# Two conditioned transformer blocks with attention, pooling mixers and feed-forward layers

A Trainium2 kernel in Tile, and a series of changes to it. Each change is traced through the code, then its result is given.

The kernel runs two transformer blocks over 512 tokens of width 1024, held as eight `self.x` tiles, with each weight slab and the activation it multiplies split into a high and a low float32r part that `mm3` multiplies in three matmuls. In the first block the Python function `weave` interleaves the tracing of three generators: `main` (attention), `fill` (pooling mixer and output projections) and `ada` (modulation vectors in `self.mod[0]`), always resuming the one with the smallest share of its declared weight. Scores go from PSUM banks to `pe` tiles, are scaled on `nc.gpsimd` in `soft_n`, and reach the value matmuls through `soft_b` and `soft_c`. The scheduler derives data dependences from the traced order, so a read traced before a write sees the older value. Slot counts of the tags and the edges that `in_turn` adds limit what may be reordered.

## The inputs

The reference program's inputs, by name, type and shape:

~~~text
x: float32 [1, 512, 1024]
c: float32 [1, 1024]
w_ada: float32 [1, 1024, 6144]
b_ada: float32 [1, 6144]
norm1_g: float32 [1, 1024]
w_in: float32 [1, 1024, 1280]
q_norm_g: float32 [1, 64]
k_norm_g: float32 [1, 64]
w_pool: float32 [1, 4, 128, 128]
pool_scale: float32 [1, 512]
w_out: float32 [1, 1024, 1024]
norm2_g: float32 [1, 1024]
w_up: float32 [1, 1024, 5632]
conv_w: float32 [1, 3, 5632]
conv_b: float32 [1, 5632]
w_down: float32 [1, 2816, 1024]
c_2: float32 [1, 1024]
w_ada_2: float32 [1, 1024, 6144]
b_ada_2: float32 [1, 6144]
g_pre_mix_2: float32 [1, 1024]
w_in_2: float32 [1, 1024, 5704]
w_up_a_2: float32 [1, 512, 1024]
w_up_b_2: float32 [1, 512, 1024]
w_out_2: float32 [1, 1024, 1024]
g_post_mix_2: float32 [1, 1024]
g_pre_ffn_2: float32 [1, 1024]
w_ff1_2: float32 [1, 1024, 4096]
w_ff2_2: float32 [1, 4096, 1024]
g_post_ffn_2: float32 [1, 1024]
~~~

## The kernel

This version passes the check below. Parts that the changes do not touch are left out, as marked.

~~~python
import math
import numpy as np
import concourse.bass as bass
import concourse.tile as tile
from concourse import mybir
F32 = mybir.dt.float32
F32R = mybir.dt.float32r
AF = mybir.ActivationFunctionType
ALU = mybir.AluOpType
AX = mybir.AxisListType
T = 512
D = 1024
KC = 8
NTB = 4
EPS = 1e-6
NEG = -1.0e30
FAR = -3.0e38
GONE = -3.4e38
SET_SIGMOID = 2
SET_LN_EXP = 6
FF1_PIECES = ((0, 8), (8, 6), (14, 4), (18, 4))
FF2_PIECES = ((0, 8), (8, 8), (16, 8), (24, 4), (28, 4))
P1={('up',0),('wo_pool',0)}
POOL_LO = {("up", 1), ("w_up", 0), ("w_up", 1), ("qkb", 0), ("qkb", 1), ("ff1", 0), ("ff1", 1), ("w_down", 3, 1), ("wo2", 3), ("wo2", 2)}
TURN=1
TT=3
ATT_A=30000
LAG_A=2
LAG_1=2
ATT_B=24500
TOPK=45000
HEAD=12000
ADA0=15000
KP=400
ADAP=set()
ADAT=35000
MT=76000
PTM=100
UP={0}
ALL = slice(0, T)
HALVES = (slice(0, T // 2), slice(T // 2, T))
POOL_WINDOWS = (2, 4, 8, 16)
def weave(*gens):
    live = [[0.0, i, g, float(tot)] for i, (g, tot) in enumerate(gens)]
    while live:
        live.sort(key=lambda e: (e[0], e[1]))
        e = live[0]
        try:
            e[0] += next(e[2]) / e[3]
        except StopIteration:
            live.remove(e)
def slab_cols(n):
    return 256 if n > 4 else 512
def ff_plan(pieces):
    plan, done = [], 0
    end = sum(pieces[-1])
    for p, (j0, n) in enumerate(pieces):
        stop = end if p + 2 >= len(pieces) else j0 + n + 2
        plan += [("up", j) for j in range(done, stop)] + [("down", p)]
        done = stop
    return plan
def take(g, n):
    for _ in range(n):
        for c in g:
            yield c
            break
def late(g, cost):
    yield cost
    yield from g
def drain(g):
    for _ in g:
        pass
class Slabs:
# ... lines 74 to 82 left out
    def add(self, key, src, k, c):
        self.todo.append((key, src, k, c))
    def load_to(self, n):
        K = self.K
        while self.nload < min(n, len(self.todo), self.cap):
            key, src, k, c = self.todo[self.nload]
            raw = K.wraw.tile([128, 2048], F32, name="raw", tag="raw")
            K.nc.sync.dma_start(raw[:, :k * c], src)
            self.raw[self.nload] = raw
            if key[0] == "up":
                self.rawt[self.nload] = raw
            self.nload += 1
    def split_to(self, q):
        K, P = self.K, self.parts
        q = min(q, P * len(self.todo))
        while self.nsplit < q:
# ... lines 99 to 102 left out
            if p == 0:
# ... lines 104 to 109 left out
                else:
                    hi = K.whl.tile([128, 2048], F32R, name="whi", tag="whi")
                    lo = K.whl.tile([128, 2048], F32R, name="wlo", tag="wlo")
# ... lines 113 to 123 left out
    def get(self, key):
        i = self.nget
        assert self.todo[i][0] == key, (self.todo[i][0], key)
        self.split_to(self.parts * (i + 1))
        self.nget += 1
        self.cur = i
        del self.hl[i]
        return self.chunks.pop(i)
    def raw_of(self, key):
        i = self.nget
        assert self.todo[i][0] == key
        self.load_to(i + 1)
        return self.rawt[i]
    def tick(self, frac):
        self.split_to(int(self.parts * (self.cur + self.lead + frac) + 1e-6))
class Kern:
    def __init__(self, tc, io):
        self.tc, self.nc, self.io = tc, tc.nc, io
        self._lo = 0
        self.lo_cycle = ("v",)
    def lo_eng(self, i, key):
        if key in POOL_LO or key in P1:
            return self.nc.gpsimd
        return self.nc.vector if self.lo_cycle[i % len(self.lo_cycle)] == "v" else self.nc.gpsimd
    def act_load(self, idx):
        nc = self.nc
        ins = mybir.InstLoadActFuncSet(name=nc.get_next_instruction_name(), act_func_set_id=idx, ins=[], outs=[])
        nc.scalar.add_instruction(ins)
        return nc.cur_bb.bb.instructions
    def behind(self, ins, first):
        self.tc.add_manual_dep(ins, first.name,
                               mybir.DependencyInfo(mybir.DependencyClass.NoSync, mybir.DependencyReason.DATA),
                               reason="in turn")
    def table(self, idx=None):
# ... lines 158 to 160 left out
        users = [i for i in traced[n0:] if getattr(i, "func", None) in (AF.Exp, AF.Ln, AF.Sigmoid, AF.Abs)]
        if last is not None:
            for i in users:
                self.behind(i, last)
# ... lines 165 to 167 left out
        for i in users:
            self.behind(load, i)
        if not users:
            self.behind(load, [i for i in traced if i.engine == load.engine][-2])
        self.loaded = (len(nc.cur_bb.bb.instructions), load)
    def bank(self, tag, dt=F32):
        t = self.ps.tile([128, 512], dt, name="ps" + tag, tag=tag, bufs={"a": 3, "b": 3, "c": 2}[tag])
        return t
    def mm3(self, ps, lh, ll, rh, rl, start, stop, **kw):
        mm = self.nc.tensor.matmul
        mm(ps, lh, rh, start=start, stop=False, **kw)
        mm(ps, lh, rl, start=False, stop=False, **kw)
        mm(ps, ll, rh, start=False, stop=stop, **kw)
    def setup(self, ctx):
        tc, nc, io = self.tc, self.nc, self.io
        enter = ctx.enter_context
        self.const = enter(tc.tile_pool(name="const", bufs=1))
        self.main = enter(tc.tile_pool(name="main", bufs=1))
        self.wraw = enter(tc.tile_pool(name="wraw", bufs=3))
        self.whl = enter(tc.tile_pool(name="whl", bufs=2))
        self.tmp = enter(tc.tile_pool(name="tmp", bufs=2))
        self.ps = enter(tc.tile_pool(name="ps", bufs=1, space=bass.MemoryType.PSUM))
        main, const = self.main, self.const
        cols = const.tile([128, io["cols"].shape[1]], F32, name="cols")
# ... lines 192 to 197 left out
        self.x = [main.tile([128, T], F32, name=f"x{k}") for k in range(KC)]
        ones = const.tile([128, 128], F32, name="ones")
        nc.gpsimd.memset(ones, 1.0)
        self.ones = ones
        identr = const.tile([128, 128], F32R, name="identr")
# ... lines 203 to 206 left out
        nones = self.tmp.tile([128, 128], F32, name="nones", tag="ht")
        nc.gpsimd.memset(nones, -1.0)
        nonesr = const.tile([128, 128], F32R, name="nonesr")
        nc.gpsimd.tensor_copy(nonesr, nones)
        self.nones = nonesr
        ntri = const.tile([128, 128], F32R, name="ntri")
# ... lines 213 to 215 left out
        cmask = const.tile([128, 128], F32, name="cmask")
# ... lines 217 to 220 left out
        smask = const.tile([128, 384], F32R, name="smask")
        zero = self.tmp.tile([128, 384], F32, name="zero", tag="ht")
# ... lines 223 to 226 left out
        self.eps = const.tile([128, 1], F32, name="eps")
        nc.gpsimd.memset(self.eps, EPS)
        self.HH = main.tile([128, KC, T], F32R, name="HH")
        self.HL = main.tile([128, KC, T], F32R, name="HL")
        self.hh = [self.HH[:, k] for k in range(KC)]
        self.hl = [self.HL[:, k] for k in range(KC)]
        self.mod = [const.tile([128, 48], F32, name=f"mod{b}") for b in range(2)]
    def ada_vec(self, which):
        nc = self.nc
        c = self.adap.tile([128, D], F32, name="c", tag="c", bufs=1)
        sg = self.adap.tile([128, D], F32, name="sg", tag="ada", bufs=3)
        nc.sync.dma_start(c, self.io["c"][which].to_broadcast([128, D]))
        nc.scalar.activation(sg, c, AF.Sigmoid)
        nc.vector.tensor_tensor(c, c, sg, op=ALU.mult)
        self.c = c
    def ada_load(self, which, block):
        a = self.adap.tile([128, D], F32, name="ada", tag="ada", bufs=3)
        self.nc.sync.dma_start(a, self.io["w_ada"][which][block])
        return a
    def ada_dot(self, which, a, col):
        nc = self.nc
        nc.vector.scalar_tensor_tensor(a, a, 1.0, self.c, op0=ALU.mult, op1=ALU.mult,
                                       accum_out=self.mod[which][:, col:col + 1])
    def in_turn(self):
        traced = self.nc.cur_bb.bb.instructions
        ins = traced[-1]
        for i in reversed(traced[self.loaded[0]:-1]):
            if i.engine == ins.engine:
                self.behind(ins, i)
                return
    def ada_run(self, which, groups, after):
        nc = self.nc
        todo = [g * KC + m for g in groups for m in range(KC)]
        q = [self.ada_load(which, b) for b in todo[:2]]
        for i, b in enumerate(todo):
            if i + 2 < len(todo):
                q.append(self.ada_load(which, todo[i + 2]))
            a = q.pop(0)
            if which == 0 and i % 8 in ADAP:
                nc.gpsimd.tensor_tensor(a, a, self.c, op=ALU.mult)
                nc.scalar.activation(a, a, AF.Copy, accum_out=self.mod[which][:, b:b + 1])
            else:
                self.ada_dot(which, a, b)
                self.in_turn()
            if b % KC == KC - 1:
                g = b // KC
                sl = slice(g * KC, (g + 1) * KC)
                md = self.mod[which][:, sl]
                nc.vector.tensor_tensor(md, md, self.col[f"b_ada{which}"][:, sl], op=ALU.add)
                if g in after:
                    after[g]()
            yield 1100
    def gain(self, which, g, gname, name, plus_one=True):
        t = self.const.tile([128, KC], F32, name=name)
        self.nc.vector.scalar_tensor_tensor(t, self.mod[which][:, g * KC:(g + 1) * KC],
                                            1.0 if plus_one else 0.0, self.col[gname],
                                            op0=ALU.add, op1=ALU.mult)
        return t
    def stat_add(self, k, src, ts=ALL):
# ... lines 286 to 290 left out
        sq = self.tmp.tile([128, T], F32, name="sq", tag="sq")[:, :ts.stop - ts.start]
# ... lines 292 to 294 left out
    def stat_tiles(self, pool):
        self.acc = [pool.tile([128, T], F32, name=f"acc{i}") for i in range(2)]
        self.rstd = pool.tile([128, T], F32, name="rstd")
    def stat_sum(self, ts=ALL):
        st = self.bank("c")[:, :ts.stop - ts.start]
        for i in range(2):
            self.nc.tensor.matmul(st, self.ones, self.acc[i][:, ts], start=i == 0, stop=i == 1)
        return st
    def stat_end(self, ts=ALL):
        return self.rstd_of(self.stat_sum(ts), ts=ts)
    def rsqrt(self, r, u, t, between=None, src=None):
# ... lines 306 to 310 left out
        nc.scalar.activation(r, r, AF.Exp, scale=-0.5)
        if between is not None:
            between()
        nc.vector.tensor_tensor(t, r, r, op=ALU.mult)
        nc.vector.scalar_tensor_tensor(t, t, -0.5, u, op0=ALU.mult, op1=ALU.mult)
        nc.vector.scalar_tensor_tensor(r, t, 1.5, r, op0=ALU.add, op1=ALU.mult)
    def rstd_of(self, st, between=None, ts=ALL):
        nc = self.nc
        n = ts.stop - ts.start
        r = self.rstd[:, ts]
        u = self.tmp.tile([128, T], F32, name="var", tag="ht")[:, :n]
        t = self.tmp.tile([128, T], F32, name="nwt", tag="ht")[:, :n]
        nc.vector.tensor_scalar(u, st, 1.0 / D, EPS, op0=ALU.mult, op1=ALU.add)
        self.rsqrt(r, u, t, between, st)
        return r
    def h_chunk(self, k, rstd, gs, sh, between=None, ts=ALL):
        nc = self.nc
        t = self.tmp.tile([128, T], F32, name="ht", tag="ht")[:, :ts.stop - ts.start]
        nc.vector.scalar_tensor_tensor(t, self.x[k][:, ts], gs, rstd, op0=ALU.mult, op1=ALU.mult)
        hi, lo = self.hh[k][:, ts], self.hl[k][:, ts]
        nc.scalar.activation(hi, t, AF.Identity, bias=sh)
        if between is not None:
            between()
        nc.vector.scalar_tensor_tensor(lo, t, sh, hi.bitcast(F32), op0=ALU.add, op1=ALU.subtract)
        return self.hh[k], self.hl[k]
    def block(self, ps, w, c0, act, ks, width=128):
        wh, wl = w
        n = len(ks)
        for i, (kw, ka) in enumerate(ks):
            ah, al = act[ka]
            self.mm3(ps, wh[kw][:, c0:c0 + width], wl[kw][:, c0:c0 + width], ah, al, i == 0, i == n - 1)
            yield 650
    def halves(self, ws, act, ks, use, then):
        def mm(m, ps, ts, i):
            (wh, wl), c0 = ws[m]
            kw, ka = ks[i]
            ah, al = act[ka]
            self.mm3(ps, wh[kw][:, c0:c0 + 128], wl[kw][:, c0:c0 + 128], ah[:, ts], al[:, ts],
                     m % 2 == 0 and i == 0, i == len(ks) - 1, skip_group_check=True)
        for ts in HALVES:
            for m0 in range(0, KC, 4):
# ... lines 352 to 359 left out
                for m in range(4):
                    if not outer:
                        for i in range(len(ks)):
                            mm(m0 + m, ps[m], ts, i)
# ... lines 364 to 368 left out
    def qkv(self, pool):
        nc, io = self.nc, self.io
        gs = self.const.tile([128, KC], F32, name="gs1")
        sh = self.const.tile([128, KC], F32, name="sh1")
        b1 = self.const.tile([128, KC], F32, name="b1")
        self.wp = pool.tile([128, 4, 128], F32, name="wpr")
        self.band = pool.tile([128, 4, 160], F32, name="band")
        self.rq = pool.tile([128, 2, NTB, 64], F32, name="rq")
        self.rk = pool.tile([128, 2, NTB, 2, 64], F32, name="rk")
        gq = pool.tile([128, 2, 2, 64], F32, name="gqk", tag="pe", bufs=4)
# ... lines 379 to 381 left out
        def load(i):
            k = i % KC
            po, tag, bufs = places[i % 7]
            ada[i] = po.tile([128, D], F32, name="sada", tag=tag, bufs=bufs)
# ... lines 386 to 399 left out
            if i < KC:
                nc.sync.dma_start(self.x[k], io["x"][k])
                if k % 2 == 0:
                    t = (pool.tile([128, 2048], F32, name="wq", tag=("pu", "kT")[k // 2]) if k < 4 else
                         self.wraw.tile([128, 2048], F32, name="raw", tag="raw"))
                    raw[k], raw[k + 1] = t[:, :768], t[:, 768:1536]
                nc.sync.dma_start(raw[k], io["w_qkv"][k])
        def split(k):
            if k % 2 == 0:
                t = [self.whl.tile([128, 2048], F32R, name="w" + n, tag="w" + n) for n in ("hi", "lo")]
                whl[k], whl[k + 1] = [[u[:, c:c + 768] for u in t] for c in (0, 768)]
            hi, lo = whl[k]
            nc.scalar.copy(hi, raw[k])
            (nc.gpsimd if k else nc.vector).tensor_tensor(lo, raw[k], hi.bitcast(F32), op=ALU.subtract)
# ... lines 414 to 419 left out
        acc = pool.tile([128, T], F32, name="acc", tag="pe", bufs=4)
        self.brow = pool.tile([128, 768], F32, name="brow")
        self.rs1 = self.const.tile([128, NTB], F32, name="rs1")
        def prod(k):
            hi, lo = self.h[k]
            rh, rl = whl[k]
            for tb in range(NTB):
# ... lines 427 to 429 left out
                self.mm3(kv[tb // 2][:, (tb % 2) * 256:(tb % 2) * 256 + 256], hi[:, ts], lo[:, ts],
                         rh[:, 512:], rl[:, 512:], start=k == 0 and tb % 2 == 0, stop=k == KC - 1,
                         skip_group_check=True)
        for k in range(KC):
            load(k + 6)
            kk = slice(k, k + 1)
            self.ada_dot(0, ada.pop(k), KC + k)
            nc.vector.scalar_tensor_tensor(gs[:, kk], self.mod[0][:, KC + k:KC + k + 1], b1[:, kk],
                                           self.col["norm1_g"][:, kk], op0=ALU.add, op1=ALU.mult)
# ... lines 439 to 443 left out
            sq = self.tmp.tile([128, T], F32, name="sq", tag="sq") if k else acc
# ... lines 445 to 451 left out
        for tb in range(NTB):
            nc.tensor.matmul(st[:, tb:tb + 1], acc[:, tb * 128:(tb + 1) * 128], self.ones[:, :1], start=True,
                             stop=True)
        prod(KC - 1)
        rows = self.brow, pool.tile([128, 768], F32, name="brow1", tag="hst", bufs=2)
        def shift(k):
            if k < 2:
                load(k + 14)
            kk = slice(k, k + 1)
            self.ada_dot(0, ada.pop(KC + k), k)
            nc.vector.tensor_tensor(sh[:, kk], self.mod[0][:, kk], self.col["b_ada0"][:, kk], op=ALU.add)
            if k == 0:
# ... lines 464 to 468 left out
            else:
                t = pool.tile([128, 768], F32, name="brow2", tag="hst", bufs=2)
# ... lines 471 to 473 left out
        su = self.tmp.tile([128, 2, NTB], F32, name="su1", tag="ht")
# ... lines 475 to 491 left out
    def add_rows(self):
        nc = self.nc
        ps = [self.bank("c") for _ in range(2)]
        nc.tensor.matmul(ps[1][:, :256], self.ones, self.brow[:, 512:], start=True, stop=True)
        nc.tensor.matmul(ps[0], self.ones, self.brow[:, :512], start=True, stop=True)
        for x, c in ((self.kf, 0), (self.v1, 128)):
            nc.vector.tensor_tensor(x, x, ps[1][:, None, c:c + 128].to_broadcast([128, NTB, 128]), op=ALU.add)
        nc.scalar.copy(self.brow[:, :512], ps[0])
# ... lines 500 to 508 left out
    def head_norm_rope(self, pool, x, cos, sin, eng):
        nc = self.nc
        sq = self.tmp.tile([128, T], F32, name="hsq", tag="sq")
        sv = sq.rearrange("p (a b) -> p a b", b=64)
        nc.scalar.activation(sv, x, AF.Square)
        ss = pool.tile([128, 8], F32, name="hss", tag="hss", bufs=2)
        su = pool.tile([128, 2, 8], F32, name="hsu", tag="hsu", bufs=2)
# ... lines 516 to 527 left out
    def k_prep(self, pool):
# ... lines 529 to 534 left out
        st = [pool.tile([128, 8, 2, 64], F32R, name="hst", tag="hst", bufs=2) for _ in range(2)]
# ... lines 536 to 548 left out
    def q_prep(self, pool, tb):
# ... lines 550 to 557 left out
        st = pool.tile([128, 8, 2, 64], F32R, name="hst", tag="hst", bufs=2)
        nc.scalar.copy(st[:, :, 0], qf)
        nc.vector.tensor_tensor(st[:, :, 1], qf, st[:, :, 0].bitcast(F32), op=ALU.subtract)
        qT = self.qT[tb] = pool.tile([128, 8, 128], F32R, name="qT", tag="qT", bufs=2)
# ... lines 562 to 568 left out
    def u_pool(self, pool):
        nc, io = self.nc, self.io
        wp, band = self.wp, self.band
        u = pool.tile([128, NTB, 512], F32, name="pu", tag="pu")
        ur = pool.tile([128, T], F32, name="ur", tag="pe", bufs=4)
        for s in range(2):
            raw = self.W.raw_of(("up", s))
            wh, wl = self.W.get(("up", s))
            for half in range(2):
                ps = self.bank("a")
                for i in range(2):
                    ts = slice((2 * half + i) * 128, (2 * half + i + 1) * 128)
                    for k in range(KC):
                        hh, hl = self.h[k]
                        self.mm3(ps[:, i * 256:(i + 1) * 256], hh[:, ts], hl[:, ts], wh[k], wl[k],
                                 i == 0 and k == 0, k == KC - 1, skip_group_check=True)
                        if k % 2:
                            yield 650
# ... lines 587 to 598 left out
        ps = self.bank("a")
        nc.tensor.matmul(ps, self.ones, ur, start=True, stop=True)
        nc.scalar.copy(ur, ps)
        for tb in range(NTB):
# ... lines 603 to 606 left out
        for g in range(4):
            lo, hi = POOL_WINDOWS[g] // 2 - 1, POOL_WINDOWS[g] // 2
            ps = self.bank("a")
            for tb in range(NTB):
# ... lines 611 to 617 left out
                for a, b, c in cuts:
                    nc.tensor.matmul(ps[:, a:b], u[:, tb, g * 128:(g + 1) * 128], band[:, g, c:c + b - a],
                                     start=a == 0, stop=tb == 3, skip_group_check=True)
                yield 300
            pm = self.tmp.tile([128, T], F32, name="pm", tag="ht")
            nc.scalar.copy(pm, ps)
            if last is not None:
                self.pool_out(wp, *last)
                yield 850
# ... lines 627 to 629 left out
    def pool_out(self, wp, g, pm):
        nc = self.nc
        ps = self.bank("a")
        nc.tensor.matmul(ps, wp[:, g], pm, start=True, stop=True)
        hi, lo = self.hh[4 + g], self.hl[4 + g]
        scale = self.col["pool_scale"][:, g:g + 1]
        nc.scalar.activation(hi, ps, AF.Copy, scale=scale)
        nc.vector.scalar_tensor_tensor(lo, ps, scale, hi.bitcast(F32), op0=ALU.mult, op1=ALU.subtract)
    def soft_a(self, pool, lhsT, rhs, W, Wn, mask, scale):
# ... lines 639 to 642 left out
        e = pool.tile([128, T], F32, name="pe", tag="pe", bufs=4)
        st = pool.tile([128, 4], F32, name="pst", tag="pst", bufs=6)
        if mask is None:
            nc.vector.tensor_reduce(st[:, 1:2], ps[:, :W], axis=AX.X, op=ALU.max, negate=True)
            if scale != 1.0:
                nc.vector.tensor_scalar(st[:, 1:2], st[:, 1:2], scale, None, op0=ALU.mult)
# ... lines 649 to 657 left out
    def soft_n(self, e, st, W):
        nc = self.nc
        nc.vector.reciprocal(st[:, 3:4], st[:, 2:3])
        nc.gpsimd.tensor_scalar(e[:, :W], e[:, :W], st[:, 3:4], 1.0, op0=ALU.mult, op1=ALU.mult)
    def soft_b(self, e, W, pT, hh):
# ... lines 663 to 668 left out
        self.alt = getattr(self, "alt", 0) + 1
        if self.alt % PTM if self.alt < 33 else self.alt % 2:
            nc.scalar.copy(dst, ps[:, :W])
        else:
            nc.vector.tensor_copy(dst, ps[:, :W])
    def soft_c(self, out, pT, first, nb, vs):
        nc = self.nc
        for j in range(nb):
            for hh in range(2):
                nc.tensor.matmul(out[64 * hh:64 * hh + 64], vs(j, hh), pT[:, hh, j],
                                 start=first and j == 0, stop=j == nb - 1,
                                 tile_position=(0, 64 * hh), skip_group_check=True)
    def soft_units(self, pool, units, arrive, q, k, v, out, causal, mask, scale, done, lag=2):
        st, pTs = {}, {}
        for i in range(len(units) + lag + 1):
            if 0 < i <= len(units):
                self.soft_n(*st[i - 1][0], st[i - 1][1])
            if i < len(units):
                qb, p, hh = units[i]
                yield from arrive(i)
                W = 128 * (qb + 1) if causal else T
# ... lines 690 to 693 left out
            if 0 <= j < len(units):
                qb, p, hh = units[j]
                (e, s), W = st.pop(j)
                if hh == 0:
                    pTs[qb, p] = pool.tile([128, 2, NTB, 128], F32, name="pT", tag="pT", bufs=2)
# ... lines 699 to 708 left out
    def att1(self, pp, sp):
# ... lines 710 to 712 left out
        def arrive(i):
            if i % 8 == 0:
                if i == 0:
                    yield from self.q_prep(pp, 0)
                if i < 24:
                    yield from self.q_prep(pp, i // 8 + 1)
                self.prepped = i // 8
        def out(qb, p):
            if p == 0:
                banks[qb] = self.bank("b")
            return banks[qb][:, p * 128:(p + 1) * 128], p == 0
# ... lines 724 to 732 left out
        yield from self.soft_units(
            sp, units, arrive, lambda qb, p, hh: self.qT[qb][:, 2 * p + hh],
            lambda p, hh: (self.kT[:, p // 2, 0], self.kT[:, p // 2, 1]),
            lambda p, j, hh: self.v1[:, j, 64 * (p // 2):64 * (p // 2) + 64], out, False, None, 1.0, done, LAG_1)
    def w_out1(self, name, act):
        nc = self.nc
        for s in range(2):
            w = self.W.get((name, s))
            for b in range(4):
                m = s * 4 + b
                ps = self.bank("b")
                for c in self.block(ps, w, b * 128, act, [(k, k) for k in range(4)]):
                    yield c
                self.W.tick((b + 1) / 4)
                while not self.ready:
                    yield 50
                nc.vector.scalar_tensor_tensor(self.x[m], ps, self.mod[0][:, 2 * KC + m:2 * KC + m + 1],
                                               self.x[m], op0=ALU.mult, op1=ALU.add)
    def w_out1_end(self, act, then):
        nc = self.nc
        w = [self.W.get(("wo_att", s)) for s in range(2)]
        def use(m, ps, ts):
            x = self.x[m][:, ts]
            nc.vector.scalar_tensor_tensor(x, ps, self.mod[0][:, 2 * KC + m:2 * KC + m + 1], x,
                                           op0=ALU.mult, op1=ALU.add)
            self.stat_add(m, x, ts)
        yield from self.halves([(w[m // 4], m % 4 * 128) for m in range(KC)], act, [(k, k) for k in range(4)],
                               use, then)
    def norm_to_h(self, gs, sh, ts=ALL):
        rstd = self.stat_end(ts)
        for k in range(KC):
            self.h[k] = self.h_chunk(k, rstd, gs[:, k:k + 1], sh[:, k:k + 1], ts=ts)
    def first_blocks(self, keys):
        ws = [self.W.get(k) for k in keys]
        ps = [self.bank(t) for t in "aaab"]
        for ts in HALVES:
            for b in range(4):
                wh, wl = ws[b // 2]
                c0 = b % 2 * 128
                for k in range(KC):
                    ah, al = self.h[k]
                    self.mm3(ps[b][:, ts], wh[k][:, c0:c0 + 128], wl[k][:, c0:c0 + 128], ah[:, ts], al[:, ts],
                             ts.start == 0 and k == 0, k == KC - 1, skip_group_check=True)
                if ts.start and b > 1:
                    self.W.tick((b - 1) / 2)
        return ps
    def ff1_up(self, pool, j):
# ... lines 780 to 784 left out
        for b in range(2):
# ... lines 786 to 794 left out
            u = pool.tile([128, T], F32, name=f"u{b}", tag=f"u{b}", bufs=2)
# ... lines 796 to 801 left out
            if b == 0:
                sg = pool.tile([128, T], F32, name="sg", tag="sg", bufs=2)
# ... lines 804 to 808 left out
    def new_act(self, pool, j, t, ts=ALL, dst=None):
        nc = self.nc
        if dst is None:
            dst = (pool.tile([128, T], F32R, name="gh", tag="gh", bufs=11),
                   pool.tile([128, T], F32R, name="gl", tag="gl", bufs=11))
# ... lines 814 to 817 left out
    def down(self, name, p, j0, n, use, then):
        c = slab_cols(n)
        if then is not None:
            w = [self.W.get((name, p, s)) for s in range(D // c)]
            yield from self.halves([(w[m * 128 // c], m * 128 % c) for m in range(KC)], self.act,
# ... lines 823 to 833 left out
    def ff1_down(self, p, j0, n, last):
        nc = self.nc
        def use(m, ps, ts):
            x = self.x[m][:, ts]
            nc.vector.scalar_tensor_tensor(x, ps, self.mod[0][:, 5 * KC + m:5 * KC + m + 1], x,
                                           op0=ALU.mult, op1=ALU.add)
            if last:
                self.stat_add(m, x, ts)
# ... lines 842 to 845 left out
        for j in range(j0, j0 + n):
            del self.act[j]
    def ff_order(self, pieces, up, down):
        for kind, i in ff_plan(pieces):
            if kind == "up":
                yield from up(i)
            else:
                yield from down(i, *pieces[i], i + 1 == len(pieces))
    def block1(self, ctx):
# ... lines 855 to 857 left out
        with ExitStack() as es:
            self.adap = es.enter_context(tc.tile_pool(name="adap", bufs=1))
            with tc.tile_pool(name="b1", bufs=1) as pool:
                self.qf = pool.tile([128, NTB, T], F32, name="qf")
                self.kf = pool.tile([128, NTB, 128], F32, name="kf")
                self.v1 = pool.tile([128, NTB, 128], F32, name="v1")
                self.qT = {}
                with tc.manual_schedule():
                    self.lo_cycle = ("p",)
                    self.W.cap = 0
                    self.qkv(pool)
                    self.W.cap = 10 ** 6
                    self.lo_cycle = ("v",)
                self.loaded = (len(nc.cur_bb.bb.instructions), self.lnexp)
                self.kT = pool.tile([128, 2, 2, T], F32R, name="kT", tag="kT")
                self.sh2 = self.mod[0][:, 3 * KC:4 * KC]
                self.mixed = -1
                mix = {k: (self.hh[k], self.hl[k]) for k in range(KC)}
                def g2():
                    self.gs2 = self.gain(0, 4, "norm2_g", "gs2")
                def g1():
                    self.ready = True
                self.ready = False
                ada = self.ada_run(0, (2, 4, 3, 5), {2: g1, 4: g2})
                end = self.w_out1_end(mix, lambda ts: self.norm_to_h(self.gs2, self.sh2, ts))
                def main():
                    yield HEAD
                    self.add_rows()
                    yield from self.k_prep(pool)
                    yield from self.att1(pool, pool)
                def fill():
                    yield from self.u_pool(pool)
                    yield from self.w_out1("wo_pool", {k: mix[4 + k] for k in range(4)})
                    self.acc, self.rstd = [self.qf[:, i] for i in range(2)], self.qf[:, 2]
                    yield from take(end, 32)
                    assert self.mixed >= 2 and self.prepped == 3
                weave((main(), MT), (fill(), 29000 + 20800 + 10400), (late(take(ada, 24), ADA0), ADAT))
                drain(end)
            self.up0 = self.first_blocks([("w_up", j) for j in range(2)])
            self.table(SET_SIGMOID)
            self.shA = self.mod[1][:, :KC]
            with tc.tile_pool(name="ff1", bufs=1) as pool:
                self.stat_tiles(pool)
                def ada2():
                    yield from ada
                    self.ada_vec(1)
                    def g1():
                        self.gsA = self.gain(1, 1, "g_pre_mix", "gsA")
                    def g2():
                        self.gpA = self.gain(1, 2, "g_post_mix", "gpA", False)
                    def g4():
                        self.gsB = self.gain(1, 4, "g_pre_ffn", "gsB")
                    def g5():
                        self.gpB = self.gain(1, 5, "g_post_ffn", "gpB", False)
                    yield from self.ada_run(1, range(6), {1: g1, 2: g2, 4: g4, 5: g5})
                weave((self.ff_order(FF1_PIECES, lambda j: self.ff1_up(pool, j), self.ff1_down),
                       528 * 650), (ada2(), 64 * 1100))
    def slot(self, tag, dt=F32):
        return self.po.tile([128, T], dt, name=tag, tag=tag)
    def rope16(self, pool, x, n, cs, sn):
        nc = self.nc
        u = pool.tile([128, 4, 16], F32, name="ru", tag="ru", bufs=1)
        nc.gpsimd.tensor_tensor(u[:, :n, :8], x[:, :, 8:16], sn[:, :, :8], op=ALU.mult)
        nc.gpsimd.tensor_tensor(u[:, :n, 8:], x[:, :, :8], sn[:, :, 8:], op=ALU.mult)
        nc.gpsimd.tensor_tensor(x[:, :, :16], x[:, :, :16], cs, op=ALU.mult)
        nc.gpsimd.tensor_tensor(x[:, :, :16], x[:, :, :16], u[:, :n], op=ALU.add)
    def rope_tb(self, tb, n):
        return [self.rope2[:, f, tb][:, None].to_broadcast([128, n, 16]) for f in range(2)]
    def idx_k(self, pool):
# ... lines 927 to 933 left out
        kw = self.tmp.tile([128, T], F32, name="kw", tag="ht")
# ... lines 935 to 939 left out
        kf = self.tmp.tile([128, NTB, 64], F32, name="kf", tag="ht")
        self.wis = pool.tile([128, NTB, 8], F32, name="wis")
# ... lines 942 to 958 left out
    def idx_q(self, pool, s):
# ... lines 960 to 962 left out
        for tb in (1, 2, 3):
# ... lines 964 to 973 left out
            qf = self.tmp.tile([128, 4, 64], F32, name="qf", tag="ht")
# ... lines 975 to 983 left out
    def idx_scores(self, pool, s, qb, st):
        nc = self.nc
        qT = pool.tile([128, 4, 128], F32R, name="qiT", tag="qiT", bufs=2)
# ... lines 987 to 994 left out
        W = 128 * (qb + 1)
        m = self.mask[qb]
        for i in range(4):
# ... lines 998 to 1001 left out
            r = self.tmp.tile([128, T], F32, name="rel", tag="sq")
# ... lines 1003 to 1013 left out
    def topk(self, pool):
        nc = self.nc
        for qb in (1, 2, 3):
            while self.scored < qb:
                yield 100
            m = self.mask[qb]
            for r in range(16):
                m8 = pool.tile([128, 8], F32, name="m8", tag="m8", bufs=4)
# ... lines 1022 to 1025 left out
    def proj_v(self, key, dst):
        nc = self.nc
        wh, wl = self.W.get(key)
        for g in range(2):
            ps = self.bank("b")
            for i in range(2):
                tb = 2 * g + i
                ts = slice(tb * 128, (tb + 1) * 128)
                for k in range(KC):
                    hh, hl = self.h[k]
                    self.mm3(ps[:, i * 256:(i + 1) * 256], hh[:, ts], hl[:, ts], wh[k], wl[k],
                             i == 0 and k == 0, k == KC - 1, skip_group_check=True)
                    if k % 2:
                        yield 650
# ... lines 1040 to 1042 left out
    def stacks(self, pool):
        return [pool.tile([128, 2, T], F32R, name=n, tag=n, bufs=2) for n in ("sq", "skA", "skB")]
# ... lines 1045 to 1073 left out
    def att_b(self, pool, p, fill):
        nc = self.nc
        while ("b", p) not in self.st:
            yield next(fill)
        S, kA, kB = self.st[("b", p)]
# ... lines 1079 to 1082 left out
        for hh in range(2):
            z = [self.bank("a") for _ in range(3)]
            for j, bk, c0, n in geo:
                for i, kk in enumerate((kA, kB)):
                    nc.tensor.matmul(z[bk][:, c0:c0 + n], kk[:, hh, j * 128:(j + 1) * 128], S[:, hh, T - n:],
                                     start=i == 0 and j < 3, stop=False, skip_group_check=True)
                nc.tensor.matmul(z[bk][:, c0:c0 + 256], self.identr,
                                 self.smask[:, :256] if j == 3 else self.smask[:, 128:],
                                 start=False, stop=True, skip_group_check=True)
            if hh:
                self.zdone = p
            yield 1200
            a = [pool.tile([128, wid[bk]], F32, name=f"at{hh}{bk}", tag=f"at{hh}{bk}") for bk in range(3)]
            sp = []
            for bk in range(3):
# ... lines 1098 to 1102 left out
                hi = pool.tile([128, wid[bk]], F32R, name=f"sh{bk}", tag=f"sh{bk}")
                lo = pool.tile([128, wid[bk]], F32R, name=f"sl{bk}", tag=f"sl{bk}")
# ... lines 1105 to 1108 left out
            for j, bk, c0, n in geo:
                for j2, b2, c2, n2 in geo[j:]:
                    lt = self.ntri if j2 == j else self.nones
                    nn = min(n, n2)
                    for i in range(2):
                        nc.tensor.matmul(z[bk][:, c0 + n - nn:c0 + n], lt, sp[b2][i][:, c2 + n2 - nn:c2 + n2],
                                         start=False, stop=j2 == 3 and i == 1, skip_group_check=True)
                    yield 300
            for bk in range(3):
# ... lines 1118 to 1120 left out
            at[hh] = a
        while self.nv <= p // 2:
            yield next(fill)
        out = self.bank("c")
        vv = self.vv[p // 2]
        for j, bk, c0, n in geo:
            o = c0 + (128 if j == 3 else 0)
            for hh in range(2):
                h = 2 * (p % 2) + hh
                nc.tensor.matmul(out[64 * hh:64 * hh + 64, 128 * j:], vv[:, j, h * 64:h * 64 + 64],
                                 at[hh][bk][:, o:c0 + n], start=j == 0, stop=j == 3,
                                 tile_position=(0, 64 * hh), skip_group_check=True)
            yield 900
        o = self.o["b"][p] = self.slot(f"ob{p}")
        nc.scalar.copy(o, out)
        self.odone = p
    def proj_a(self, pool, tp, p):
        nc = self.nc
        wh, wl = self.W.get(("qka", p))
        S = self.stacks(pool)
        for g in range(2):
            ps = self.bank("b")
            for i in range(2):
                tb = 2 * g + i
                ts = slice(tb * 128, (tb + 1) * 128)
                for k in range(KC):
                    hh, hl = self.h[k]
                    self.mm3(ps[:, i * 256:(i + 1) * 256], hh[:, ts], hl[:, ts], wh[k], wl[k],
                             i == 0 and k == 0, k == KC - 1, skip_group_check=True)
                    if k % 2:
                        yield 650
# ... lines 1152 to 1154 left out
            xf = self.tmp.tile([128, 2, 4, 64], F32, name="xf", tag="ht")
            if tp is None:
                st = [self.slot(f"oa{i}", F32R) for i in range(3)]
            else:
                st = [tp.tile([128, 512], F32R, name=f"xst{i}", tag=f"xst{i}", bufs=2) for i in range(3)]
# ... lines 1160 to 1171 left out
    def turn_a(self):
        nc = self.nc
        while self.turns:
            S, st, g = self.turns.pop(0)
            for kind in range(3):
# ... lines 1177 to 1185 left out
    def att_a(self, pool, fill):
# ... lines 1187 to 1189 left out
        def arrive(i):
            self.unit = i
            while ("a", i // 8) not in self.st:
                yield next(fill)
            if i % 8 == TURN:
                yield from self.turn_a()
        def out(qb, p):
            if qb == 0:
                o[p] = self.bank("b")
            return o[p][:, qb * 128:(qb + 1) * 128], qb == 0
        def done(qb, p):
            if qb == 3:
                dst = self.o["a"][p] = self.slot(f"oa{p}")
                nc.scalar.copy(dst, o[p])
        st = self.st
        yield from self.soft_units(
            pool, units, arrive, lambda qb, p, hh: st["a", p][0][:, hh, qb * 128:(qb + 1) * 128],
            lambda p, hh: (st["a", p][1][:, hh], st["a", p][2][:, hh]),
            lambda p, j, hh: self.vv[2 + p // 2][:, j, (2 * (p % 2) + hh) * 64:(2 * (p % 2) + hh) * 64 + 64],
            out, True, lambda qb: self.mask[qb], 0.125, done, LAG_A)
    def gates(self, pool, m):
        nc = self.nc
        w = self.W.get(("gate", m))
        self.gt[m] = []
        for b in range(2):
# ... lines 1215 to 1222 left out
            else:
                g = pool.tile([128, T], F32, name=f"gt{b}", tag=f"gt{b}", bufs=2)
                nc.scalar.activation(g, ps, AF.Sigmoid)
            self.gt[m].append(g)
    def merge(self, pool):
        nc = self.nc
        self.mg = {}
        for m in range(KC):
# ... lines 1231 to 1238 left out
            for i in range(2):
# ... lines 1240 to 1251 left out
                else:
                    p = pool if mm < 6 else self.po
                    hi = p.tile([128, T], F32R, name=f"mgh{mm}", tag=f"mgh{mm}" if mm < 6 else "g00")
                    lo = p.tile([128, T], F32R, name=f"mgl{mm}", tag=f"mgl{mm}" if mm < 6 else "g01")
# ... lines 1256 to 1258 left out
    def post_norm(self, y, gp, then, ts):
        nc = self.nc
        rstd = self.stat_end(ts)
        for m in range(KC):
            x, t = self.x[m][:, ts], y[m][:, ts]
            nc.vector.scalar_tensor_tensor(t, t, gp[:, m:m + 1], rstd, op0=ALU.mult, op1=ALU.mult)
            (nc.gpsimd if m % 2 else nc.vector).tensor_tensor(x, x, t, op=ALU.add)
            then(m)
    def block2(self, out):
# ... lines 1268 to 1271 left out
        with tc.tile_pool(name="b2o", bufs=1) as po:
            self.po = po
            self.o = {"a": {}, "b": {}}
            with tc.tile_pool(name="b2", bufs=1) as pool:
                rope2 = pool.tile([128, 2, NTB, 16], F32, name="rope2")
# ... lines 1277 to 1279 left out
                for qb in (1, 2, 3):
                    self.mask[qb] = pool.tile([128, 128 * (qb + 1)], F32, name=f"mask{qb}")
                self.vv = {}
                def vtile(i):
                    self.vv[i] = pool.tile([128, NTB, 256], F32, name="vv", tag="vv", bufs=3)
                    return self.vv[i]
# ... lines 1286 to 1289 left out
                with tc.tile_pool(name="b2b", bufs=1) as pb:
# ... lines 1291 to 1309 left out
                    def main():
                        for p in range(4):
                            yield from self.att_b(pb, p, fill)
                    weave((main(), 4 * ATT_B), (fill, 97000), (self.topk(pool), TOPK))
                    drain(self.turn_a())
                with tc.tile_pool(name="b2a", bufs=1) as pa:
                    def filla():
                        for p in range(1, 4):
                            while self.unit < 8 * (p - 1):
                                yield 50
                            yield from self.proj_a(pool, pa, p)
                        yield from self.gates(pa, 0)
# ... lines 1322 to 1324 left out
            with tc.tile_pool(name="b2m", bufs=1) as pm:
                self.gpool = pm
                for n in "ba":
                    self.os[n] = {}
                    for p in range(4):
                        hi = pm.tile([128, T], F32R, name=f"oh{n}{p}")
                        lo = pm.tile([128, T], F32R, name=f"ol{n}{p}")
# ... lines 1332 to 1335 left out
                for s in range(2):
                    self.W.where[("wo2", s + 2)] = lambda s=s: [
                        [pm.tile([128, 512], F32R, name=f"{n}{'ab'[s]}{p}") for p in range(4)] for n in ("oh", "ol")]
# ... lines 1339 to 1341 left out
                *self.acc, self.rstd = (pm.tile([128, T], F32, name="gs", tag=f"gt{i % 2}", bufs=2) for i in range(3))
                w = [self.W.get(("wo2", s)) for s in range(4)]
                def use(m, ps, ts):
                    nc.scalar.copy(y[m][:, ts], ps)
                    self.stat_add(m, y[m][:, ts], ts)
                def then(ts):
                    self.post_norm(y, self.gpA, lambda m: self.stat_add(m, self.x[m][:, ts], ts), ts)
                    self.norm_to_h(self.gsB, self.mod[1][:, 3 * KC:4 * KC], ts)
# ... lines 1350 to 1354 left out
        with tc.tile_pool(name="ff2", bufs=1) as pool:
            self.stat_tiles(pool)
            y = [pool.tile([128, T], F32, name=f"z{m}") for m in range(KC)]
            def use_up(j, ps, ts, dst):
                n = ts.stop - ts.start
                r = pool.tile([128, T], F32, name="r", tag="r", bufs=2)[:, :n]
                t = pool.tile([128, T], F32, name="r2", tag="r2", bufs=2)[:, :n]
                nc.scalar.activation(r, ps, AF.Relu)
                nc.gpsimd.tensor_tensor(t, r, r, op=ALU.mult)
                self.new_act(pool, j, t, ts, dst)
            def up(j):
                if j < 4:
                    return
# ... lines 1368 to 1376 left out
                def use(m, ps, ts):
                    if p == 0:
                        nc.scalar.copy(y[m][:, ts], ps)
                    else:
                        nc.vector.tensor_tensor(y[m][:, ts], ps, y[m][:, ts], op=ALU.add)
                    if last:
                        self.stat_add(m, y[m][:, ts], ts)
                def then(ts):
                    self.post_norm(y, self.gpB, lambda m: nc.sync.dma_start(out[m][:, ts], self.x[m][:, ts]), ts)
# ... lines 1386 to 1391 left out
COLS = (("b_ada0", 48), ("b_ada1", 48), ("norm1_g", 8), ("norm2_g", 8), ("pool_scale", 4),
        ("conv_w", 132), ("conv_b", 44), ("g_pre_mix", 8), ("g_post_mix", 8), ("g_pre_ffn", 8),
        ("g_post_ffn", 8))
def body(tc, io, out, stage=9):
    from contextlib import ExitStack
    nc = tc.nc
    K = Kern(tc, io)
    with ExitStack() as ctx:
        K.setup(ctx)
        W = K.W = Slabs(K, depth=3, lead=1, parts=4)
# ... lines 1402 to 1452 left out
def layout(inp):
    f = {k: np.asarray(v) for k, v in inp.items()}
    C = np.ascontiguousarray
    a = {}
    def slabs(w, c):
        kk, n = w.shape
        return C(w.reshape(kk // 128, 128, n // c, c).transpose(2, 1, 0, 3)).reshape(n // c, 128, -1)
    def kouter(w, per):
        kk, n = w.shape
        return C(w.reshape(kk // 128 // per, per, 128, n).transpose(0, 2, 1, 3)).reshape(kk // 128 // per, 128, -1)
    def col(v):
        return C(v.reshape(-1, 128).T)
# ... lines 1465 to 1514 left out
    def cut(n, i, c):
        return w[:, o[n] + i * c:o[n] + (i + 1) * c]
# ... lines 1517 to 1536 left out
def to_io(a, aps):
    io = dict(zip(a, aps))
    io["w_ada"] = [io["w_ada0"], io["w_ada1"]]
    io["c"] = [io["c0"], io["c1"]]
    io["w_down"] = [io[f"w_down{p}"] for p in range(len(FF1_PIECES))]
    io["w_ff2"] = [io[f"w_ff2{p}"] for p in range(len(FF2_PIECES))]
    return io
def kernel(**inputs):
# ... lines 1545 to 1549 left out
    for name, v in a.items():
        arrays[f"in_{name}"] = v
        args.append(nc.dram_tensor(f"in_{name}", v.shape, mybir.dt.from_np(v.dtype), kind="ExternalInput").ap())
    out = nc.dram_tensor("out_0", (KC, 128, T), F32, kind="ExternalOutput").ap()
# ... lines 1554 to 1559 left out
~~~

## The check

Each version is built for the chip and then run in the instruction-level simulator with its race detector on. The run must end, and the outputs must be finite and agree with the reference within bounds. A version can fail by a data race (a PSUM bank conflict among them), a semaphore race, a deadlock, NaN or inf, wrong values, a read of memory that it has not written, or a refusal by the build. The simulator fills memory that was never written with NaN and refuses most reads of bytes that still belong to an earlier tile. Tile gives a tile its slot at its first write; tiles of one tag take their slots in the order in which the code first writes them, while other ready work may be reordered; a deadlock over slots is found when the kernel is built.

## Change 1, to the kernel above

~~~diff
--- before.py
+++ after.py
@@ -26,16 +26,16 @@
 TT=3
 ATT_A=30000
 LAG_A=2
-LAG_1=2
+LAG_1=3
 ATT_B=24500
 TOPK=45000
 HEAD=12000
-ADA0=15000
+ADA0=9000
 KP=400
-ADAP=set()
-ADAT=35000
-MT=76000
-PTM=100
+ADAP={1,4,7}
+ADAT=36000
+MT=78800
+PTM=4
 UP={0}
 ALL = slice(0, T)
 HALVES = (slice(0, T // 2), slice(T // 2, T))
@@ -744,8 +744,6 @@
                 for c in self.block(ps, w, b * 128, act, [(k, k) for k in range(4)]):
                     yield c
                 self.W.tick((b + 1) / 4)
-                while not self.ready:
-                    yield 50
                 nc.vector.scalar_tensor_tensor(self.x[m], ps, self.mod[0][:, 2 * KC + m:2 * KC + m + 1],
                                                self.x[m], op0=ALU.mult, op1=ALU.add)
     def w_out1_end(self, act, then):
@@ -875,10 +873,7 @@
                 mix = {k: (self.hh[k], self.hl[k]) for k in range(KC)}
                 def g2():
                     self.gs2 = self.gain(0, 4, "norm2_g", "gs2")
-                def g1():
-                    self.ready = True
-                self.ready = False
-                ada = self.ada_run(0, (2, 4, 3, 5), {2: g1, 4: g2})
+                ada = self.ada_run(0, (2, 4, 3, 5), {4: g2})
                 end = self.w_out1_end(mix, lambda ts: self.norm_to_h(self.gs2, self.sh2, ts))
                 def main():
                     yield HEAD
~~~

The change raises `LAG_1` to 3, retunes the `weave` constants and `PTM`, sends some `ada_run` products to `nc.gpsimd` and `nc.scalar`, and removes the `self.ready` wait from `w_out1`. Two things are to be checked: whether every `w_out1` read of `self.mod[0]` is traced after `ada_run` finishes group 2, and whether the four `pe` slots hold `ur` and all score tiles live at that lag.

`weave` resumes the generator with the smallest share. `late` charges `ADA0` first, so block 7 of `ada_run`, with the add of `b_ada0` to group 2, is traced at (9000 + 7 × 1100)/36000 = 0.464. `fill` is weighted 29000 for `u_pool`, and `w_out1` yields 4 × 650 before its first `scalar_tensor_tensor`, which comes at 31600/60200 = 0.525. All eight columns from `2 * KC`, those that `ADAP` sends through `nc.scalar` included, are written and biased before `m = 0` reads one.

Tag `pe` has `bufs=4`. At lag 3, tile i is traced before `st.pop(j)` hands tile i-3 to `soft_b`: four score tiles, five with `ur`, so a first write can wait for a slot. The `soft_b` of tile i-3 reads nothing of tile i and may be scheduled ahead of that write; the readers of `ur` in `u_pool` read no score tile. `in_turn` ties `ada_dot` only to a Vector instruction already traced, and the reciprocal for tile i is traced one iteration later than that `soft_b`. No circle closes.

Verdict: it passes the check.

Result: the version passed the check.

## Change 2, to the kernel above

This one passes the check and is taken as given; a later change starts from it.

~~~diff
--- before.py
+++ after.py
@@ -33,7 +33,7 @@
 ADA0=15000
 KP=400
 ADAP=set()
-ADAT=35000
+ADAT=40000
 MT=76000
 PTM=100
 UP={0}
~~~

## Change 3, to the kernel above

~~~diff
--- before.py
+++ after.py
@@ -20,13 +20,13 @@
 SET_LN_EXP = 6
 FF1_PIECES = ((0, 8), (8, 6), (14, 4), (18, 4))
 FF2_PIECES = ((0, 8), (8, 8), (16, 8), (24, 4), (28, 4))
-P1={('up',0),('wo_pool',0)}
+P1 = set()
 POOL_LO = {("up", 1), ("w_up", 0), ("w_up", 1), ("qkb", 0), ("qkb", 1), ("ff1", 0), ("ff1", 1), ("w_down", 3, 1), ("wo2", 3), ("wo2", 2)}
 TURN=1
 TT=3
 ATT_A=30000
 LAG_A=2
-LAG_1=2
+LAG_1=3
 ATT_B=24500
 TOPK=45000
 HEAD=12000
~~~

The change empties `P1`, so `lo_eng` no longer sends slabs `('up',0)` and `('wo_pool',0)` to `nc.gpsimd` through it, and raises `LAG_1` from 2 to 3. Two things are to be checked: whether the four `pe` slots hold `ur` and every score tile live in `soft_units` without a circular wait, and whether the relocated `wlo` subtractions can always run before the slots they hold are needed.

Tag `pe` has `bufs=4`, shared by `ur` and the tile `e` of each unit. At lag 3, iteration i traces `soft_n` of tile i-1, then tile i, and only then `st.pop(j)` for tile i-3. That makes four score tiles, five with `ur`, so the write of tile i can wait for a slot. What frees one is `soft_b` of tile i-3, which takes no `e` but its own, or the readers of `ur` in `u_pool`; none reads tile i, and ready work may be reordered ahead of the waiting write. `in_turn` ties `ada_dot` to a Vector instruction traced earlier, and the reciprocal for tile i comes an iteration later. No circle forms.

Neither key of the old `P1` is in `POOL_LO`, and after `qkv` the cycle is `("v",)`, so both subtractions go to `nc.vector`. `get` splits all four parts before it returns a slab. `tick` goes no further than slab `cur` + 1, so slab i+2, which needs slab i's `wlo` slot of two, is split only after `get` of slab i+1. `u_pool` and `w_out1` trace slab i's matmuls before that call. The slots come free in traced order.

Verdict: it passes the check.

Result: the version passed the check.

## Change 4, on top of change 3

~~~diff
--- before.py
+++ after.py
@@ -20,7 +20,7 @@
 SET_LN_EXP = 6
 FF1_PIECES = ((0, 8), (8, 6), (14, 4), (18, 4))
 FF2_PIECES = ((0, 8), (8, 8), (16, 8), (24, 4), (28, 4))
-P1 = set()
+P1={('up',0),('wo_pool',0)}
 POOL_LO = {("up", 1), ("w_up", 0), ("w_up", 1), ("qkb", 0), ("qkb", 1), ("ff1", 0), ("ff1", 1), ("w_down", 3, 1), ("wo2", 3), ("wo2", 2)}
 TURN=1
 TT=3
~~~

The change refills `P1` with `('up',0)` and `('wo_pool',0)`, so `lo_eng` computes those two slabs' low parts on `nc.gpsimd`, while `LAG_1` stays at 3. Two things are to be checked: whether the four `pe` slots hold `ur` and every score tile that `att1` keeps live, and whether the `nc.gpsimd` order lets those `wlo` subtractions and the `soft_n` scalings all proceed without a circular wait.

`att1` passes `LAG_1` to `soft_units`, whose iteration i traces tile i before `st.pop(j)` hands tile i-3 to `soft_b`. That is four score tiles for the four slots of `pe`, and five tiles with `ur`, so a first write can wait. The slot it waits for comes from `soft_b` of tile i-3 or from the readers of `ur` in `u_pool`. None of these reads tile i, and ready work may be scheduled ahead of the write. `pst` has six slots for at most four live statistics.

`lo_eng` returns `nc.gpsimd` for both keys of `P1`. The Trainium skill, page "PSUM — Partial Sum Buffer", says the GpSimdE queue is strict FIFO, so the scheduled order decides. The subtraction needs `raw`, `whi` and a `wlo` slot freed by matmuls on an older slab; `soft_n` needs the Vector reciprocal and its own `e`. Neither reads what the other writes, and in the first block `in_turn` adds edges from `ada_dot`, a Vector instruction, only. The scheduler can place whichever is ready first: an `e` waiting for a slot holds back its own scaling, not the slab's subtraction. No circle closes.

Verdict: it passes the check.

Result: the version passed the check.

## Change 5, on top of change 2

~~~diff
--- before.py
+++ after.py
@@ -744,8 +744,6 @@
                 for c in self.block(ps, w, b * 128, act, [(k, k) for k in range(4)]):
                     yield c
                 self.W.tick((b + 1) / 4)
-                while not self.ready:
-                    yield 50
                 nc.vector.scalar_tensor_tensor(self.x[m], ps, self.mod[0][:, 2 * KC + m:2 * KC + m + 1],
                                                self.x[m], op0=ALU.mult, op1=ALU.add)
     def w_out1_end(self, act, then):
~~~

The change removes the loop in `w_out1` that yields until `self.ready` is set, leaving `g1` to set a flag that `w_out1` no longer reads. Two things are to be checked: whether each `w_out1` read of `self.mod[0]` columns from `2 * KC` is traced after `ada_run` has written and biased them, and whether `self.mixed >= 2 and self.prepped == 3` holds when `fill` asserts it.

`weave` resumes the generator with the smallest share. `late` charges 15000 and each block 1100 against `ADAT` of 40000, so `ada_dot` for column 16 is traced at 0.375, and block 7, followed by the add of `b_ada0` over columns 16 to 23, at 22700/40000 = 0.5675. `fill` is weighted 29000 for `u_pool`; `w_out1` yields 4 × 650 in its first `block` and then traces its `scalar_tensor_tensor` at 31600/60200 = 0.525. Nothing holds it there now. For `m = 0` the read of column 16 thus stands between the dot product and the add.

The scheduler keeps that order: the add waits for the read, so there is no race, and the column is written, so the value is finite. But `self.x[0]` is updated with a gate that lacks its bias.

At the assert `fill` has been charged its full 60200, so `main` has ended or been charged all of `MT`; the assert does not stop the build. The wrong 128 channels enter the sum of squares of the next norm and every later layer, and the outputs leave the bounds.

Verdict: it gives wrong values.

Result: the version gave wrong values.

~~~text
output 0 (1, 512, 1024): relative error 4.517e-01 (under 2e-2 is asked for); farthest at (0, 215, 647): -33.51945495605469 for 30.560028076171875
~~~
